# A change to a kernel

A Trainium2 kernel in Tile. Each change is traced through the code before it is run; then its result is given, and at the end why.

## The inputs

From the reference program:

~~~python
D_MODEL = 1024
BATCH = 1
SEQ = 512
DEPTH = 2
MEM_LEN = 256
HEAD_DIM = 64
N_SB_HEADS = 8
N_FOX_HEADS = 8
N_MEM_HEADS = 4
MEM_HEAD_DIM = 128
SB_W = N_SB_HEADS * HEAD_DIM
FOX_W = N_FOX_HEADS * HEAD_DIM
MEM_W = N_MEM_HEADS * MEM_HEAD_DIM
N_BRANCH = 3
IN_W = 3 * SB_W + 3 * FOX_W + N_FOX_HEADS + MEM_W
D_FF = ((8 * D_MODEL // 3 + 127) // 128) * 128
Q_BLOCK = 128
RMS_EPS = 1e-6
kernel_name = 'hybrid_sb_fox_mem_macaron'
_drawn_inputs = setup_inputs
def setup_inputs(seed: int = 0) -> dict:
    key = jax.random.key(seed)
    ks = jax.random.split(key, 32)
    L = DEPTH
    def w(k, shape, fan_in):
        return jax.random.normal(k, shape, jnp.float32) * (fan_in ** -0.5)
    def gain(k, shape):
        return 1.0 + 0.05 * jax.random.normal(k, shape, jnp.float32)
    return {
        'x': jax.random.normal(ks[0], (BATCH, SEQ, D_MODEL), jnp.float32),
        'mem': jax.random.normal(ks[1], (BATCH, MEM_LEN, D_MODEL), jnp.float32),
        'ffn1_pre_g': gain(ks[2], (L, D_MODEL)),
        'ffn1_post_g': gain(ks[3], (L, D_MODEL)),
        'ffn1_w_gate': w(ks[4], (L, D_MODEL, D_FF), D_MODEL),
        'ffn1_w_up': w(ks[5], (L, D_MODEL, D_FF), D_MODEL),
        'ffn1_w_down': w(ks[6], (L, D_FF, D_MODEL), D_FF),
        'mix_pre_g': gain(ks[7], (L, D_MODEL)),
        'mix_post_g': gain(ks[8], (L, D_MODEL)),
        'w_in': w(ks[9], (L, D_MODEL, IN_W), D_MODEL),
        'b_forget': 2.0 + 0.5 * jax.random.normal(ks[10], (L, N_FOX_HEADS), jnp.float32),
        'mem_norm_g': gain(ks[11], (D_MODEL,)),
        'w_mem_kv': w(ks[12], (L, D_MODEL, 2 * MEM_W), D_MODEL),
        'w_gate': w(ks[13], (L, D_MODEL, N_BRANCH * D_MODEL), D_MODEL),
        'b_gate': 0.02 * jax.random.normal(ks[14], (L, N_BRANCH * D_MODEL), jnp.float32),
        'w_br_sb': w(ks[15], (L, SB_W, D_MODEL), SB_W),
        'w_br_fox': w(ks[16], (L, FOX_W, D_MODEL), FOX_W),
        'w_br_mem': w(ks[17], (L, MEM_W, D_MODEL), MEM_W),
        'w_out': w(ks[18], (L, D_MODEL, D_MODEL), D_MODEL),
        'ffn2_pre_g': gain(ks[19], (L, D_MODEL)),
        'ffn2_post_g': gain(ks[20], (L, D_MODEL)),
        'ffn2_w_gate': w(ks[21], (L, D_MODEL, D_FF), D_MODEL),
        'ffn2_w_up': w(ks[22], (L, D_MODEL, D_FF), D_MODEL),
        'ffn2_w_down': w(ks[23], (L, D_FF, D_MODEL), D_FF),
    }
def setup_inputs(seed=0):
    import zlib
    import numpy as np
    out = dict(_drawn_inputs(seed))
    spreads = {}
    factors = {'mem_norm_g': 5.854, 'b_gate': 7.169}
    for name, (base, spread) in spreads.items():
        noise = np.random.default_rng([zlib.crc32(name.encode()), seed]).standard_normal(out[name].shape)
        drawn = base * np.exp(spread * noise) if base else spread * noise
        out[name] = __import__('jax').numpy.asarray(drawn.astype(out[name].dtype))
    for name, factor in factors.items():
        out[name] = (out[name] * factor).astype(out[name].dtype)
    return out
~~~

## The kernel

This version passes the check below. Parts that the changes do not touch are left out, as marked.

~~~python
import math
from contextlib import ExitStack
import concourse.bass as bass
import concourse.tile as tile
from concourse import mybir
from concourse.masks import make_identity
from concourse._compat import with_exitstack
F32 = mybir.dt.float32
F32R = mybir.dt.float32r
BF16 = mybir.dt.bfloat16
AF = mybir.ActivationFunctionType
ALU = mybir.AluOpType
AX = mybir.AxisListType
PSUM = bass.MemoryType.PSUM
P = 128
EPS = 1e-6
@with_exitstack
def kernel_body(
    ctx: ExitStack,
    tc: tile.TileContext,
    x: bass.AP,
    mem: bass.AP,
# ... lines 23 to 45 left out
):
    nc = tc.nc
    _, S, D = x.shape
    M = mem.shape[1]
    L = w_in.shape[0]
    NT = S // P
    ND = D // P
    MT = M // P
    HD = 64
    NP = 4
    NH = 8
    HEAD_ROWS = ((slice(0, HD), slice(HD, P), 0), (slice(HD, P), slice(0, HD), 1))
    NMH = 4
    FF_CHUNKS = (6, 8, 8)
    TRI = (0, 512, 896, 1152)
    TRIW = 1408
    QLO = (0, 128, 256, 256)
    cst = ctx.enter_context(tc.tile_pool(name="cst", bufs=1))
    sb = ctx.enter_context(tc.tile_pool(name="sb", bufs=1))
    ps = ctx.enter_context(tc.tile_pool(name="ps", bufs=1, space=PSUM))
    nc.scalar.preload_act_table_set("natural_log_exp_and_others")
    ident = cst.tile([P, P], F32, name="ident")
    make_identity(nc, ident)
    ident16 = cst.tile([P, P], BF16, name="ident16")
    mean_w = cst.tile([P, P], F32, name="mean_w")
    nc.vector.memset(mean_w[:], 1.0 / D)
    eps_t = cst.tile([P, 1], F32, name="eps_t")
    nc.vector.memset(eps_t[:], EPS)
    one_t = cst.tile([P, 1], F32, name="one_t")
    nc.vector.memset(one_t[:], 1.0)
    negones = cst.tile([P, P], F32R, name="negones")
    negtri = cst.tile([P, P], F32R, name="negtri")
    causal16 = cst.tile([P, P], BF16, name="causal16")
    strict16 = cst.tile([P, P], BF16, name="strict16")
    sel = cst.tile([104, NH], F32R, name="sel")
    def tmp(name):
        return sb.tile([P, S], F32, tag="f32t", bufs=5, name=name)
    BUFS = {"u": 4, "v": 6, "q": 2, "k": 2, "o": 8, "tri": 2, "raw": 2, "rs": 1, "wh": 4, "wl": 4, "f": 4}
    def stile(shape, tag, name, dt=F32R):
        return sb.tile(shape, dt, tag=tag, bufs=BUFS[tag], name=name)
    def blk(tag, name):
        return stile([P, 2, S], tag, name)
    def pbank(tag, name):
        return ps.tile([P, S], F32, tag=tag, bufs=4, name=name)
    gain_srcs = (ffn1_pre_g, ffn1_post_g, mix_pre_g, mix_post_g, ffn2_pre_g, ffn2_post_g)
    LD = L * ND
    gains = cst.tile([P, 6, L, ND], F32, name="gains")
    memg = cst.tile([P, ND], F32, name="memg")
    nbgate = cst.tile([P, L, 3 * ND], F32, name="nbgate")
    bfor = cst.tile([104, L], F32, name="bfor")
    vec0 = cst.tile([LD, P], F32, name="vec0")
    nc.sync.dma_start(vec0[:], gain_srcs[0].rearrange("l (d p) -> (l d) p", p=P))
    def first_gain():
        pt = pbank("z", "vec0_t")
        nc.tensor.transpose(pt[:, 0:LD], vec0[:], ident[0:LD, 0:LD])
        nc.scalar.copy(gains[:, 0].rearrange("p l d -> p (l d)"), pt[:, 0:LD])
# ... lines 102 to 117 left out
    def more_constants():
        nc.vector.tensor_copy(ident16[:], ident[:])
        t0 = tmp("c0")
        nc.vector.memset(t0[:, :P], -1.0)
        nc.vector.tensor_copy(negones[:], t0[:, :P])
        nc.gpsimd.affine_select(out=t0[:, P:2 * P], in_=t0[:, :P], pattern=[[-1, P]], compare_op=ALU.is_ge,
                                fill=0.0, base=0, channel_multiplier=1)
        nc.vector.tensor_copy(negtri[:], t0[:, P:2 * P])
        nc.vector.memset(t0[:, 2 * P:3 * P], 0.0)
        nc.gpsimd.affine_select(out=t0[:, 3 * P:], in_=t0[:, 2 * P:3 * P], pattern=[[-1, P]], compare_op=ALU.is_ge,
                                fill=-1e30, base=0, channel_multiplier=1)
        nc.vector.tensor_copy(causal16[:], t0[:, 3 * P:])
        nc.gpsimd.affine_select(out=t0[:, 3 * P:], in_=t0[:, 2 * P:3 * P], pattern=[[1, P]], compare_op=ALU.is_gt,
                                fill=-1e30, base=0, channel_multiplier=-1)
        nc.vector.tensor_copy(strict16[:], t0[:, 3 * P:])
        t1 = tmp("c1")
        nc.vector.memset(t1[:104, :8], 0.0)
        for c in (0, 32, 64, 96):
            nc.vector.tensor_scalar(t1[c:c + 8, :8], ident[c:c + 8, c:c + 8], -1.0, None, ALU.mult)
        nc.vector.tensor_copy(sel[:], t1[:104, :8])
        nc.vector.memset(bfor[:], 0.0)
        with nc.allow_non_contiguous_dma(reason="small vectors"):
            for c in (0, 32, 64, 96):
                nc.gpsimd.dma_start(bfor[c:c + 8, :], b_forget.rearrange("l h -> h l"))
    HALVES = (slice(0, S // 2), slice(S // 2, S))
    FULL = slice(0, S)
    def halves_of(c):
        return [h for h in HALVES if c.start <= h.start < c.stop]
    def split(h_ap, l_ap, src, scale=None):
        if scale is None:
            nc.scalar.copy(h_ap, src)
            nc.vector.tensor_tensor(l_ap, src, h_ap.bitcast(F32), ALU.subtract)
        else:
            nc.scalar.activation(h_ap, src, AF.Copy, scale=scale)
            nc.vector.scalar_tensor_tensor(l_ap, src, scale, h_ap.bitcast(F32), ALU.mult, ALU.subtract)
    def log1p_exp(t, z, bias=0.0):
        nc.scalar.activation(t, z, AF.Exp, bias=bias)
        nc.vector.tensor_scalar(t, t, 2.0 ** 62, None, ALU.min)
        nc.scalar.activation(t, t, AF.Ln, bias=one_t[:t.shape[0]])
    def sigmoid_neg(t, z, bias):
        log1p_exp(t, z, bias=bias)
        nc.vector.scalar_tensor_tensor(t, z, bias, t, ALU.add, ALU.max)
        nc.scalar.activation(t, t, AF.Exp, scale=-1.0)
    def mm3(pt, lh, ll, rh, rl, start, stop, free=False):
        nc.tensor.matmul(pt, lh, rh, start=start, stop=False, skip_group_check=free)
        nc.tensor.matmul(pt, lh, rl, start=False, stop=False, skip_group_check=free)
        nc.tensor.matmul(pt, ll, rh, start=False, stop=stop, skip_group_check=free)
    def gemm(pt, units, m, act, ks=None):
        last = sum(un.nk for un in units) - 1
        for un in units:
            for k in range(un.nk):
                kk = un.k0 + k
                if ks is not None and kk not in ks:
                    continue
                c = slice(m * P, (m + 1) * P)
                ah, al = act(kk)
                mm3(pt, un.h[:, k, c], un.l[:, k, c], ah, al, kk == 0, kk == last)
                yield 3 * pt.shape[1] * PE_US
    def pair_act(ts):
        return lambda k, c=FULL: (ts[k // 2][:, k % 2, 0, c], ts[k // 2][:, k % 2, 1, c])
    def list_act(ts):
        return lambda k, c=FULL: (ts[k][:, 0, c], ts[k][:, 1, c])
    PE_US = 1 / 2370.0
    class Unit:
        def __init__(self, src, k0, nk, c0, ncol, name, scale=None):
            self.src, self.k0, self.nk, self.c0, self.ncol, self.name, self.scale = src, k0, nk, c0, ncol, name, scale
            self.h = None
        def load(self):
            if self.h is not None:
                return
            shape = [P, self.nk, self.ncol]
            raw = stile(shape, "raw", "raw_" + self.name, F32)
            nc.sync.dma_start(raw[:], self.src[self.k0 * P:(self.k0 + self.nk) * P, self.c0:self.c0 + self.ncol]
                              .rearrange("(k p) c -> p k c", p=P))
            self.h = stile(shape, "wh", "wh_" + self.name)
            self.l = stile(shape, "wl", "wl_" + self.name)
            split(self.h[:], self.l[:], raw[:], scale=self.scale)
    def wpair(src, ktiles, c0, name, scale=None):
        return [Unit(src, k, min(4, ktiles - k), c0, 256, f"{name}_{k}", scale) for k in range(0, ktiles, 4)]
    class Queue:
        AHEAD = 4
        def __init__(self):
            self.jobs, self.at, self.gen, self.hold = [], 0, None, False
        def add(self, units, run):
            self.jobs.append((units, run))
            return len(self.jobs)
        def step(self, limit):
            while True:
                if self.gen is None:
                    if self.at >= limit:
                        return None
                    for un in self.jobs[self.at][0]:
                        un.load()
                    if not self.hold:
                        self.load_ahead()
                    self.gen = self.jobs[self.at][1]()
                for us_ in self.gen:
                    return us_
                self.gen = None
                self.at += 1
        def load_ahead(self):
            ahead, i = 0, self.at + 1
            while i < len(self.jobs) and ahead < self.AHEAD:
                for un in self.jobs[i][0]:
                    un.load()
                    ahead += 1
                i += 1
            self.hold = False
        def until(self, n):
            while self.step(n) is not None:
                pass
        def weave(self, chain, limit):
            t = 0.0
            for kind, us_ in chain:
                if kind == "pe":
                    t += us_
                    continue
                if kind == "load":
                    self.load_ahead()
                    continue
                ready = t + us_
                while t < ready:
                    dt = self.step(limit)
                    t = ready if dt is None else t + dt
    Q = Queue()
    def newton_rstd(r, nt, ms):
        nc.scalar.activation(r, ms, AF.Ln, bias=eps_t[:])
        nc.scalar.activation(r, r, AF.Exp, scale=-0.5)
        nc.vector.scalar_tensor_tensor(nt, ms, EPS, r, ALU.add, ALU.mult)
        nc.vector.scalar_tensor_tensor(nt, nt, -0.5, r, ALU.mult, ALU.mult)
        nc.vector.scalar_tensor_tensor(r, nt, 1.5, r, ALU.add, ALU.mult)
    class Norm:
        def __init__(self, name, tag=None):
            self.name, self.last = name, {}
            self.acc = stile([P, S], tag, "acc_" + name, F32) if tag else tmp("acc_" + name)
        def square(self, d, src, c):
            if d == 0:
                nc.scalar.square(self.acc[:, c], src)
                return
            sq = tmp(f"sq_{self.name}_{d}_{c.start}")
            nc.scalar.square(sq[:, c], src)
            self.accumulate(d, sq[:, c], c)
        def square2(self, i, src, c):
            n = c.stop - c.start
            sq = tmp(f"sq_{self.name}_{i}_{c.start}")
            s2 = sq[:, :2 * n].rearrange("p (e q) -> p e q", e=2)
            nc.scalar.square(s2, src)
            if i == 0:
                nc.gpsimd.tensor_tensor(self.acc[:, c], s2[:, 0], s2[:, 1], ALU.add)
            else:
                for e in range(2):
                    self.accumulate(2 * i + e, s2[:, e], c)
        def accumulate(self, d, sq, c):
            if d == ND - 1:
                self.last[c.start] = sq
            else:
                nc.gpsimd.tensor_tensor(self.acc[:, c], self.acc[:, c], sq, ALU.add)
        def rstd(self, c):
            pt = pbank("z", f"ms_{self.name}_{c.start}")
            nc.tensor.matmul(pt[:, c], mean_w[:], self.acc[:, c], start=True, stop=False)
            nc.tensor.matmul(pt[:, c], mean_w[:], self.last[c.start], start=False, stop=True)
            r = self.acc[:, c]
            newton_rstd(r, tmp(f"nt_{self.name}_{c.start}")[:, c], pt[:, c])
            return r.unsqueeze(1).broadcast_to([P, 2, c.stop - c.start])
    hT = []
    hsave = nc.dram_tensor("hsave", (ND // 2, P, 2, S), F32, kind="Internal").ap()
    def new_h(name):
        hT[:] = [stile([P, 2, S], "o", f"h{name}_{i}", F32) for i in range(ND // 2)]
    def new_f(name):
        return [stile([P, 2, S], "f", f"{name}_{i}", F32) for i in range(ND // 2)]
    class Sub:
        def __init__(self, name, g_post, g_pre, deferred=False):
            self.name, self.g_post, self.g_pre, self.deferred = name, g_post, g_pre, deferred
            self.us, self.turned = [], {}
        def begin(self):
            self.fs, self.nrm = new_f("f" + self.name), Norm("f" + self.name)
        def gained(self, d, c):
            f = self.fs[d // 2][:, d % 2]
            for h in halves_of(c):
                self.nrm.square(d, f[:, h], h)
            nc.scalar.activation(f[:, c], f[:, c], AF.Copy, scale=self.g_post[:, d:d + 1])
        def alloc(self):
            if not self.us:
                self.nxt = Norm("h" + self.name, "rs" if self.deferred else None)
                self.us = [stile([P, 2, 2, S], "u", f"us_{self.name}_{i}") for i in range(ND // 2)]
        def pre_h(self, i, c):
            for e in range(2):
                nc.scalar.activation(self.us[i][:, e, 0, c], hT[i][:, e, c], AF.Copy,
                                     scale=self.g_pre[:, 2 * i + e:2 * i + e + 1])
        def pre_l(self, i, c):
            for e in range(2):
                nc.vector.scalar_tensor_tensor(self.us[i][:, e, 1, c], hT[i][:, e, c],
                                               self.g_pre[:, 2 * i + e:2 * i + e + 1],
                                               self.us[i][:, e, 0, c].bitcast(F32), ALU.mult, ALU.subtract)
        def residual(self, c):
            r = self.nrm.rstd(c)
            for i in range(ND // 2):
                f, h = self.fs[i][:, :, c], hT[i][:, :, c]
                nc.vector.tensor_tensor(f, f, r, ALU.mult)
                nc.vector.tensor_tensor(h, h, f, ALU.add)
                if self.deferred:
                    self.pre_h(i, c)
                    if i > 0:
                        self.pre_l(i - 1, c)
                else:
                    self.nxt.square2(i, h, c)
                    for e in range(2):
                        nc.scalar.activation(f[:, e], h[:, e], AF.Copy, scale=self.g_pre[:, 2 * i + e:2 * i + e + 1])
            if self.deferred:
                self.pre_l(ND // 2 - 1, c)
                for i in range(ND // 2):
                    self.nxt.square2(i, hT[i][:, :, c], c)
        def normed(self, c):
            r = self.nxt.rstd(c)
            for i in range(ND // 2):
                f = self.fs[i][:, :, c]
                nc.vector.tensor_tensor(f, f, r, ALU.mult)
                split(self.us[i][:, :, 0, c], self.us[i][:, :, 1, c], f)
        def token_h(self):
            self.hs = [stile([P, D], "v", f"hs{t}", F32) for t in range(NT)]
            for t in range(NT):
                for hf in range(2):
                    self.turn(hT, t, hf)
                    (nc.scalar.copy if hf else nc.vector.tensor_copy)(self.hs[t][:, hf * S:(hf + 1) * S], self.turned.pop((t, hf))[:])
                    yield 0.45
        def turn(self, src, t, hf):
            pt = self.turned[t, hf] = pbank("z", f"tt{t}_{hf}")
            for e in range(4):
                nc.tensor.transpose(pt[:, e * P:(e + 1) * P], src[2 * hf + e // 2][:, e % 2, t * P:(t + 1) * P], ident[:])
        def finish(self, c):
            tiles = range(c.start // P, c.stop // P)
            yield ("wait", W_RSTD)
            if c == HALVES[0]:
                for t in tiles:
                    self.turn(self.fs, t, 0)
            n = len(tiles)
            pt = pbank("z", f"ms_out{c.start}")
            for i, t in enumerate(tiles):
                for k, sq in enumerate((self.nrm.acc[:, c], self.nrm.last[c.start])):
                    nc.tensor.matmul(pt[:, i:i + 1], sq[:, i * P:(i + 1) * P], mean_w[:, 0:1],
                                     start=(i == 0 and k == 0), stop=(i == n - 1 and k == 1))
            st = sb.tile([P, 2 * n], F32, tag="st4", bufs=4, name=f"rst{c.start}")
            r, nt = st[:, :n], st[:, n:]
            newton_rstd(r, nt, pt[:, :n])
            for hf in range(2):
                for t in tiles:
                    if (t, hf) not in self.turned:
                        self.turn(self.fs, t, hf)
            yield ("pe", 1.5)
            for hf in range(2):
                for i, t in enumerate(tiles):
                    o = self.hs[t][:, hf * S:(hf + 1) * S]
                    nc.vector.scalar_tensor_tensor(o, self.turned.pop((t, hf))[:], r[:, i:i + 1], o, ALU.mult, ALU.add)
                    nc.sync.dma_start(out[0, t * P:(t + 1) * P, hf * S:(hf + 1) * S], o)
            if c == HALVES[0]:
                yield ("wait", 5.0)
                for t in range(c.stop // P, NT):
                    self.turn(self.fs, t, 0)
                yield ("pe", 0.9)
        def factors(self):
            yield ("wait", W_DF0)
            self.nxt.rstd(HALVES[0])
            yield ("pe", 0.9)
            yield ("wait", W_DF1)
            self.nxt.rstd(HALVES[1])
            yield ("pe", 0.9)
        def chain(self, c):
            self.alloc()
            Q.hold = True
            yield ("wait", W_RSTD)
            self.residual(c)
            yield ("load", 0)
            yield ("pe", 0.9)
            if self.deferred:
                if c == HALVES[0]:
                    yield ("wait", W_DF)
                else:
                    yield from self.factors()
                return
            yield ("wait", W_RES)
            self.normed(c)
            yield ("pe", 0.9)
            yield ("wait", W_U)
    W_DF, W_DF0, W_DF1 = 9.0, 4.0, 12.0
    W_RSTD, W_RES, W_U = 2.0, 8.0, 2.5
    def ffn(l, src, wg, wu, wd, dst, name, aside=None):
        hid, st = {}, {}
        tags = ["q"] * 2 + ["k"] * 2 + ["o"] * 4 + ["v"] * 2
        act = lambda k, c=FULL: pair_act(src.us)(k, c)
        def hidden(f, pg, pu):
            s, r = tmp(f"s{name}_{f}"), src.nxt.acc
            nc.vector.tensor_tensor(s[:], pg[:], r[:], ALU.mult)
            nc.scalar.activation(s[:], s[:], AF.Silu)
            nc.vector.tensor_tensor(s[:], pu[:], s[:], ALU.mult)
            nc.gpsimd.tensor_tensor(s[:], s[:], r[:], ALU.mult)
            hid[f] = blk(tags[f % len(tags)], f"hid{name}_{f}")
            split(hid[f][:, 0], hid[f][:, 1], s[:])
            if f == sum(FF_CHUNKS) - 1:
                tc.keep_in_program_order(nc.scalar.preload_act_table_set("natural_log_exp_and_others"))
        def halved(f, ug, uu, half):
            if half == 0:
                st["p"] = [pbank("mm", f"p{x}{name}_{f + m}") for x in "gu" for m in range(2)]
            c = HALVES[half]
            for i, pt in enumerate(st["p"]):
                yield from gemm(pt[:, c], (ug, uu)[i // 2], i % 2, lambda k: act(k, c))
            if half == 1:
                for m in range(2):
                    hidden(f + m, st["p"][m], st["p"][2 + m])
        def gates(f, ug):
            st[f] = [pbank("mm", f"pg{name}_{f + m}") for m in range(2)]
            for m in range(2):
                yield from gemm(st[f][m][:], ug, m, act)
        def ups(f, uu):
            for m in range(2):
                pu = pbank("mm", f"pu{name}_{f + m}")
                yield from gemm(pu[:], uu, m, act)
                hidden(f + m, st[f][m], pu)
        def down_out(ci, d, pt, c):
            if ci == 0 and d == 0:
                dst.begin()
            f = dst.fs[d // 2][:, d % 2, c]
            if ci == 0:
                nc.scalar.copy(f, pt[:, c])
            else:
                nc.vector.tensor_tensor(f, f, pt[:, c], ALU.add)
            if ci == len(FF_CHUNKS) - 1:
                dst.gained(d, c)
        f0, marks = 0, {}
        for ci, nch in enumerate(FF_CHUNKS):
            for f in range(f0, f0 + nch, 2):
                ug = wpair(wg[l], ND, f * P, f"g{name}_{f}")
                uu = wpair(wu[l], ND, f * P, f"u{name}_{f}")
                if f == 0:
                    marks["first_a"] = Q.add(ug + uu, lambda ug=ug, uu=uu: halved(0, ug, uu, 0))
                    marks["first_b"] = Q.add([], lambda ug=ug, uu=uu: halved(0, ug, uu, 1))
                else:
                    Q.add(ug, lambda f=f, ug=ug: gates(f, ug))
                    Q.add(uu, lambda f=f, uu=uu: ups(f, uu))
            if ci == 0 and name == "a0":
                Q.add([], vectors)
            if aside is not None and ci == len(FF_CHUNKS) - 1:
                Q.add([], aside)
            hact = lambda k, c=FULL, f0=f0: (hid[f0 + k][:, 0, c], hid[f0 + k][:, 1, c])
            down(wd[l, f0 * P:(f0 + nch) * P], nch, hact, lambda d, pt, c, ci=ci: down_out(ci, d, pt, c),
                 f"d{name}_{ci}", marks if ci == len(FF_CHUNKS) - 1 else None)
            f0 += nch
        return marks
    def down(w, ktiles, act, emit, name, marks=None, slow_k=None):
        st = {}
        def group(dp, un):
            for m in range(2):
                d = 2 * dp + m
                pt = pbank("mm", f"p{name}_{d}")
                yield from gemm(pt[:], un, m, act)
                emit(d, pt, FULL)
        def late(uns, half):
            if half == 0:
                st["p"] = [pbank("mm", f"p{name}_{ND // 2 + i}") for i in range(4)]
            c = HALVES[half]
            for i, pt in enumerate(st["p"]):
                yield from gemm(pt[:, c], uns[i // 2], i % 2, lambda k: act(k, c))
                emit(ND // 2 + i, pt, c)
        def slow(uns):
            pts = [pbank("mm", f"p{name}_{i}") for i in range(4)]
            for ks in (range(slow_k), range(slow_k, ktiles)):
                for i, pt in enumerate(pts):
                    yield from gemm(pt[:], uns[i // 2], i % 2, act, ks)
                    if ks.stop == ktiles:
                        emit(i, pt, FULL)
        uns = [wpair(w, ktiles, dp * 256, f"{name}_{dp}") for dp in range(ND // 2)]
        if slow_k is not None:
            Q.add(uns[0] + uns[1], lambda: slow(uns[:2]))
        for dp in range(2 if slow_k is not None else 0, 2 if marks is not None else ND // 2):
            Q.add(uns[dp], lambda dp=dp: group(dp, uns[dp]))
        if marks is not None:
            marks["late_a"] = Q.add(uns[2] + uns[3], lambda: late(uns[2:], 0))
            marks["late_b"] = Q.add([], lambda: late(uns[2:], 1))
    mem_rstd = cst.tile([P, MT, 2], F32, name="mem_rstd")
    def mem_norm(l, mn):
        mn[:] = [stile([P, ND, M], "tri", f"mn{l}_{i}") for i in range(2)]
        raws = []
        for t in range(MT):
            raw = stile([P, D], "v", f"mraw{l}_{t}", F32)
            nc.sync.dma_start(raw[:], mem[0, t * P:(t + 1) * P, :])
            if l == 0:
                ss = mem_rstd[:, t]
                nc.scalar.activation(mn[t][:, 0:D // M], raw[:].rearrange("p (a b) -> p a b", b=M), AF.Square,
                                     accum_out=ss[:, 0:1])
                nc.vector.tensor_scalar(ss[:, 0:1], ss[:, 0:1], 1.0 / D, EPS, ALU.mult, ALU.add)
                nc.scalar.activation(ss[:, 1:2], ss[:, 0:1], AF.Ln)
                nc.scalar.activation(ss[:, 1:2], ss[:, 1:2], AF.Exp, scale=-0.5)
                nc.vector.tensor_scalar(ss[:, 0:1], ss[:, 0:1], ss[:, 1:2], None, ALU.mult)
                nc.vector.tensor_scalar(ss[:, 0:1], ss[:, 0:1], ss[:, 1:2], None, ALU.mult)
                nc.vector.tensor_scalar(ss[:, 0:1], ss[:, 0:1], -0.5, 1.5, ALU.mult, ALU.add)
                nc.vector.tensor_scalar(ss[:, 1:2], ss[:, 1:2], ss[:, 0:1], None, ALU.mult)
            nc.vector.tensor_scalar(raw[:], raw[:], mem_rstd[:, t, 1:2], None, ALU.mult)
            raws.append(raw)
        yield 0.0
        for i in range(ND // 2):
            pt = pbank("z", f"mt{l}_{i}")
            for j in range(2):
                for t in range(MT):
                    nc.tensor.transpose(pt[:, j * M + t * P:j * M + (t + 1) * P],
                                        raws[t][:, (2 * i + j) * P:(2 * i + j + 1) * P], ident[:])
            for j in range(2):
                d = 2 * i + j
                src = pt[:, j * M:(j + 1) * M]
                nc.scalar.activation(mn[0][:, d], src, AF.Copy, scale=memg[:, d:d + 1])
                nc.vector.scalar_tensor_tensor(mn[1][:, d], src, memg[:, d:d + 1],
                                               mn[0][:, d].bitcast(F32), ALU.mult, ALU.subtract)
            yield 0.45
    def mem_kv(l, mn, ks, vs):
        mact = lambda k: (mn[0][:, k], mn[1][:, k])
        def keys(c, un):
            kt = stile([P, 2, 2, M], "v", f"mk{l}_{c}")
            for m in range(2):
                pt = pbank("mm", f"pmk{l}_{c}_{m}")
                yield from gemm(pt[:, :M], un, m, mact)
                split(kt[:, 0, m], kt[:, 1, m], pt[:, :M])
            ks.append(kt)
        def values(c, un):
            vt = stile([P, 2, MT, 256], "v", f"mv{l}_{c}")
            pt = yield from vproj(un, mact, range(MT), f"pmv{l}_{c}")
            split(vt[:, 0].rearrange("p t c -> p (t c)"), vt[:, 1].rearrange("p t c -> p (t c)"), pt[:])
            vs.append(vt)
        for c in range(2):
            un = wpair(w_mem_kv[l], ND, c * 256, f"mk{l}_{c}")
            Q.add(un, lambda c=c, un=un: keys(c, un))
        for c in range(2):
            un = wpair(w_mem_kv[l], ND, 512 + c * 256, f"mv{l}_{c}")
            last = Q.add(un, lambda c=c, un=un: values(c, un))
        return last
# ... lines 550 to 563 left out
    def tri_tile(name):
        t = stile([P, 2, TRIW], "tri", name)
        nc.gpsimd.memset(t[:, :, TRI[3]:TRI[3] + P].bitcast(F32), 0.0)
        return t
    def attend(pv, j, vts, pj, tri, ot, name):
        r, rl, _ = HEAD_ROWS[j]
        for kt in range(NT):
            lo = QLO[kt]
            v = vts[kt // 2][:, 2 * (kt % 2) + pj, 2 * j:2 * j + 2, :].rearrange("p e c -> p (e c)")
            for part in range(2):
                nc.tensor.matmul(pv[:, lo:], v, tri[:, part, TRI[kt]:TRI[kt] + S - lo], start=(kt == 0 and part == 0),
                                 stop=(kt == NT - 1 and part == 1), skip_group_check=True)
        s = tmp("s" + name)
        nc.scalar.copy(s[r], pv[rl])
        nc.vector.tensor_tensor(s[r], pv[r], s[r], ALU.add)
        split(ot[r, 0], ot[r, 1], s[r])
    def stick_head(q, k, vts, pj, j, ot, name):
# ... lines 581 to 603 left out
        yield ("pe", 1.5)
        yield ("wait", W_SB0)
        wt = tri_tile("w" + name)
        for kt in order:
# ... lines 608 to 623 left out
        yield ("pe", 2.0)
        yield ("wait", W_SB1)
        attend(pbank("mm", "pv" + name), j, vts, pj, wt, ot, name)
        yield ("pe", 1.2)
    def fox_head(q, k, vts, pj, j, hd, cs, ot, name):
# ... lines 629 to 631 left out
        for i in range(NT):
# ... lines 633 to 640 left out
            st = sb.tile([P, 2], F32, tag="st", bufs=8, name=f"st{name}_{i}")
# ... lines 642 to 647 left out
        yield ("pe", 2.6)
        yield ("wait", W_FX0)
        tri = tri_tile("pt" + name)
        for kt in range(NT):
# ... lines 652 to 657 left out
        yield ("pe", 1.1)
        yield ("wait", W_FX1)
        attend(pbank("mm", "pv" + name), j, vts, pj, tri, ot, name)
        yield ("pe", 1.2)
    def mem_head(q, ks, vs, hd, ot, name):
        scale = P ** -0.5
        pts = []
        for i2 in range(NT // 2):
# ... lines 666 to 672 left out
            st = sb.tile([P, 4], F32, tag="st4", bufs=4, name=f"st{name}_{i2}")
            p = tmp(f"p{name}_{i2}")
            nc.vector.tensor_reduce(st[:, 0:2], pz[:].rearrange("p (e m) -> p e m", e=2), AX.X, ALU.max, negate=True)
            nc.vector.tensor_scalar(st[:, 0:2], st[:, 0:2], scale, None, ALU.mult)
            for e in range(2):
                c = slice(e * M, (e + 1) * M)
                nc.scalar.activation(p[:, c], pz[:, c], AF.Exp, bias=st[:, e:e + 1], scale=scale,
                                     accum_out=st[:, 2 + e:3 + e])
            nc.vector.reciprocal(st[:, 2:4], st[:, 2:4])
# ... lines 682 to 684 left out
            pts.append(p)
        yield ("pe", 1.3)
        yield ("wait", W_MM0)
        tri = stile([P, 2, TRIW], "tri", "pt" + name)
        for kt in range(MT):
            pt = pbank("z", f"pt{name}_{kt}")
# ... lines 691 to 693 left out
            c = slice(kt * S, (kt + 1) * S)
            split(tri[:, 0, c], tri[:, 1, c], pt[:])
        yield ("pe", 0.9)
        yield ("wait", W_MM1)
        pv = pbank("mm", "pv" + name)
        for kt in range(MT):
            c = slice(kt * S, (kt + 1) * S)
            vc = slice((hd % 2) * P, (hd % 2 + 1) * P)
            v = vs[hd // 2]
            mm3(pv[:], v[:, 0, kt, vc], v[:, 1, kt, vc], tri[:, 0, c], tri[:, 1, c], kt == 0, kt == MT - 1)
        split(ot[:, 0], ot[:, 1], pv[:])
        yield ("pe", 1.3)
    W_SB0, W_SB1 = 7.0, 7.0
    W_FX0, W_FX1 = 6.0, 5.0
    W_MM0, W_MM1 = 4.0, 3.5
    def forget_cumsum(l, act, holder):
        raw = sb.tile([P, ND, NH], F32, tag="wfr", bufs=1, name=f"wfr{l}")
        with nc.allow_non_contiguous_dma(reason="eight columns"):
            nc.sync.dma_start(raw[:], w_in[l, :, 3072:3080].rearrange("(k p) c -> p k c", p=P))
        wf = [stile([P, ND, 104], "v", f"wf{l}_{i}") for i in range(2)]
        for i in range(2):
            nc.vector.memset(wf[i][:].bitcast(F32), 0.0)
        for c in (0, 32, 64, 96):
            split(wf[0][:, :, c:c + 8], wf[1][:, :, c:c + 8], raw[:])
        pt = pbank("mm", f"pfl{l}")
        for k in range(ND):
            mm3(pt[:104], wf[0][:, k], wf[1][:, k], *act(k), k == 0, k == ND - 1)
            yield 3 * S * PE_US
        a, b = tmp(f"fa{l}"), tmp(f"fb{l}")
        nc.vector.tensor_scalar(b[:104], pt[:104], bfor[:, l:l + 1], -1.0, ALU.add, ALU.mult)
        log1p_exp(a[:104], b[:104])
        nc.vector.tensor_tensor(a[:104], b[:104], a[:104], ALU.max)
        nc.vector.tensor_tensor_scan(b[:104], one_t[:104].broadcast_to([104, S]), a[:104], 0.0, ALU.mult, ALU.subtract)
        cs = sb.tile([104, S], F32R, tag="cs", bufs=1, name=f"cs{l}")
        nc.vector.tensor_copy(cs[:], b[:104])
        for c in (32, 96):
            nc.vector.tensor_tensor(cs[c:c + 8], b[c:c + 8], cs[c:c + 8].bitcast(F32), ALU.subtract)
        holder["cs"] = cs
    def mixing(l, src, ks, vs, dst):
        act = lambda k, c=FULL: pair_act(src.us)(k, c)
        st, marks = {}, {}
        def q_mem(uns, half):
            if half == 0:
                st["p"] = [pbank("mm", f"pqm{l}_{i}") for i in range(NMH)]
            c = HALVES[half]
            for i, pt in enumerate(st["p"]):
                yield from gemm(pt[:, c], uns[i // 2], i % 2, lambda k: act(k, c))
            if half == 1:
                st["qm"] = [blk("qk"[i % 2], f"qm{l}_{i}") for i in range(NMH)]
                for i in range(NMH):
                    split(st["qm"][i][:, 0], st["qm"][i][:, 1], st["p"][i][:])
        def v_half(br, c, un):
            for i in range(NT // 2):
                vt = stile([P, 4, 4, HD], "v", f"v{l}_{br}_{c}_{i}")
                st.setdefault(("v", br, c), []).append(vt)
                pt = yield from vproj(un, act, (2 * i, 2 * i + 1), f"pv{l}_{br}_{c}_{i}")
                split(vt[:, :, 0:4:3, :], vt[:, :, 1:3, :], pt[:].rearrange("p (a e c) -> p a e c", a=4, e=2))
        def proj(key, un, scale):
            nm = f"{key[0]}{l}_{key[1]}_{key[2]}"
            pt = pbank("mm", "p" + nm)
            yield from gemm(pt[:], [un], 0, act)
            if key[0] == "q":
                t = st[key] = blk("q", nm)
                for r, ro, j in HEAD_ROWS:
                    split(t[r, j], t[ro, j], pt[r], scale=scale)
            else:
                t = st[key] = stile([P, 3, S], "k", nm)
# ... lines 761 to 763 left out
        def project(br, p):
            base = br * 1536
            if p % 2 == 0:
                un = wpair(w_in[l], ND, base + 1024 + p * P, f"v{l}_{br}_{p}")
                Q.add(un, lambda: v_half(br, p // 2, un))
            for x, off, scale in (("q", 0, 0.125), ("k", 512, None)):
                un1 = Unit(w_in[l], 0, ND, base + off + p * P, P, f"{x}{l}_{br}_{p}")
                marks[br, p] = Q.add([un1], lambda x=x, un1=un1, scale=scale: proj((x, br, p), un1, scale))
# ... lines 772 to 810 left out
        def out_emit(d, pt, c):
            if d == 0:
                dst.begin()
                new_h(f"m{l}")
                for i in range(ND // 2):
                    nc.sync.dma_start(hT[i][:], hsave[i])
            nc.scalar.copy(dst.fs[d // 2][:, d % 2, c], pt[:, c])
            dst.gained(d, c)
        down(w_out[l], ND, lambda k, c=FULL: list_act(st["ms"])(k, c), out_emit, f"wo{l}", marks, slow_k=6)
        def run():
# ... lines 821 to 824 left out
            def mems():
                gens = [mem_head(st["qm"][i], ks, vs, i, st["o", 2][i], f"m{l}_{i}") for i in range(NMH)]
                def part(g):
                    for kind, us_ in g:
                        yield (kind, us_)
                        if kind == "wait":
                            return
                yield from part(gens[0])
                for i in range(NMH):
                    if i + 1 < NMH:
                        yield from ((k_, u_) for k_, u_ in part(gens[i + 1]) if k_ == "pe")
                    yield from gens[i]
            Q.weave(mems(), marks[0, 0])
            for br in range(2):
                st["o", br] = [blk("o", f"o{l}_{br}_{p}") for p in range(NP)]
                for p in range(NP):
                    Q.until(marks[br, p])
                    q, k = st.pop(("q", br, p)), st.pop(("k", br, p))
                    vt = st["v", br, p // 2]
                    for j in range(2):
                        nm = f"{'sf'[br]}{l}_{p}_{j}"
                        ot = st["o", br][p]
                        if br == 0:
                            head = stick_head(q, k, vt, p % 2, j, ot, nm)
                        else:
                            head = fox_head(q, k, vt, p % 2, j, 2 * p + j, st["cs"], ot, nm)
                        Q.weave(head, marks["m", br, p])
                Q.until(marks["m", br, NP - 1])
        marks["run"] = run
        return marks
    LAYERS = range(L)
    kvs = [([], []) for _ in LAYERS]
    subs = [Sub("x", None, gains[:, 0, 0], True)]
    for l in LAYERS:
        subs.append(Sub(f"a{l}", gains[:, 1, l], gains[:, 2, l]))
        subs.append(Sub(f"b{l}", gains[:, 3, l], gains[:, 4, l], True))
        subs.append(Sub(f"c{l}", gains[:, 5, l], gains[:, 0, l + 1] if l < L - 1 else None, l < L - 1))
    def start(sub, half):
        c = HALVES[half]
        for t in range(2 * half, 2 * half + 2):
            ts_ = slice(t * P, (t + 1) * P)
            for hf in range(2):
                pt = pbank("z", f"xt{t}_{hf}")
                for e in range(4):
                    d = 4 * hf + e
                    nc.tensor.transpose(pt[:, e * P:(e + 1) * P], xraw[t][:, d * P:(d + 1) * P], ident[:])
                for i in range(2):
                    nc.vector.tensor_copy(hT[2 * hf + i][:, :, ts_],
                                          pt[:, i * 256:(i + 1) * 256].rearrange("p (e q) -> p e q", e=2))
            yield ("pe", 0.9)
        if half == 0:
            first_gain()
        for i in range(ND // 2):
            sub.pre_h(i, c)
            sub.pre_l(i, c)
        for i in range(ND // 2):
            sub.nxt.square2(i, hT[i][:, :, c], c)
        if half == 1:
            yield from sub.factors()
    def boundary(sub, before, now, after):
        Q.until(before["late_a"])
        Q.weave(sub.chain(HALVES[0]), now)
        Q.until(before["late_b"])
        Q.weave(sub.chain(HALVES[1]), after)
    new_h("x")
    subs[0].alloc()
    xraw = [stile([P, D], "v", f"xraw{t}", F32) for t in range(NT)]
    mc = None
    for l in LAYERS:
        i, mn = 3 * l, []
        ma = ffn(l, subs[i], ffn1_w_gate, ffn1_w_up, ffn1_w_down, subs[i + 1], f"a{l}",
                 lambda l=l, mn=mn: mem_norm(l, mn))
        kv_end = mem_kv(l, mn, *kvs[l])
        mb = mixing(l, subs[i + 1], *kvs[l], subs[i + 2])
        if l == 0:
            for half in range(2):
                for t in range(2 * half, 2 * half + 2):
                    nc.sync.dma_start(xraw[t][:], x[0, t * P:(t + 1) * P, :])
                for un in Q.jobs[0][0][2 * half:2 * half + 2]:
                    un.load()
                Q.weave(start(subs[0], half), ma["first_b"])
            more_constants()
        else:
            boundary(subs[i], mc, mc["late_b"], ma["first_b"])
        boundary(subs[i + 1], ma, kv_end, mb["first_a"])
        mb["run"]()
        mc = ffn(l, subs[i + 2], ffn2_w_gate, ffn2_w_up, ffn2_w_down, subs[i + 3], f"c{l}",
                 subs[i + 3].token_h if l == L - 1 else None)
        boundary(subs[i + 2], mb, mb["late_b"], mc["first_b"])
    Q.until(mc["late_a"])
    Q.weave(subs[-1].finish(HALVES[0]), mc["late_b"])
    Q.until(mc["late_b"])
    for step in subs[-1].finish(HALVES[1]):
        pass
_INS = ['x', 'mem', 'ffn1_pre_g', 'ffn1_post_g', 'ffn1_w_gate', 'ffn1_w_up', 'ffn1_w_down',
        'mix_pre_g', 'mix_post_g', 'w_in', 'b_forget', 'mem_norm_g', 'w_mem_kv', 'w_gate', 'b_gate',
        'w_br_sb', 'w_br_fox', 'w_br_mem', 'w_out',
        'ffn2_pre_g', 'ffn2_post_g', 'ffn2_w_gate', 'ffn2_w_up', 'ffn2_w_down']
def kernel(**inputs):
    import numpy as _np
    import concourse.bacc as _bacc
    from concourse.bass_utils import run_bass_kernel_spmd as _run
    nc = _bacc.Bacc("TRN2", target_bir_lowering=False, num_devices=1)
    arrays, args = {}, []
    for name in _INS:
        a = _np.ascontiguousarray(inputs[name])
        arrays[f"in_{name}_dram"] = a
        args.append(nc.dram_tensor(f"in_{name}_dram", a.shape, mybir.dt.from_np(a.dtype), kind="ExternalInput").ap())
    args.append(nc.dram_tensor("out_0_dram", (1, 512, 1024), F32, kind="ExternalOutput").ap())
    with tile.TileContext(nc) as tc:
        kernel_body(tc, *args)
    r = _run(nc, [arrays], core_ids=[0])
    return r.results[0]["out_0_dram"]
~~~

## The check

Each version is built for the chip and then run in the instruction-level simulator with its race detector on. The run must end, and the outputs must be finite and agree with the reference within bounds. A version can fail by a data race, a semaphore race, a deadlock, NaN or inf, wrong values, a read of memory that it has not written, or a refusal by the build. The simulator fills memory that was never written with NaN and refuses most reads of bytes that still belong to an earlier tile. Tile gives a tile its slot at its first write; tiles of one tag take their slots in the order in which the code first writes them, while other ready work may be reordered; a deadlock over slots is found when the kernel is built.

## Change 1, to the kernel above

~~~diff
--- before.py
+++ after.py
@@ -180,6 +180,7 @@
     PE_US = 1 / 2370.0
     class Unit:
         def __init__(self, src, k0, nk, c0, ncol, name, scale=None):
+            self.tags = ("wh", "wl")
             self.src, self.k0, self.nk, self.c0, self.ncol, self.name, self.scale = src, k0, nk, c0, ncol, name, scale
             self.h = None
         def load(self):
@@ -189,9 +190,13 @@
             raw = stile(shape, "raw", "raw_" + self.name, F32)
             nc.sync.dma_start(raw[:], self.src[self.k0 * P:(self.k0 + self.nk) * P, self.c0:self.c0 + self.ncol]
                               .rearrange("(k p) c -> p k c", p=P))
-            self.h = stile(shape, "wh", "wh_" + self.name)
-            self.l = stile(shape, "wl", "wl_" + self.name)
-            split(self.h[:], self.l[:], raw[:], scale=self.scale)
+            if isinstance(self.tags, str):
+                both = stile([P, 2] + shape[1:], self.tags, "w_" + self.name)
+                self.h, self.l = both[:, 0], both[:, 1]
+            else:
+                self.h = stile(shape, self.tags[0], "wh_" + self.name)[:]
+                self.l = stile(shape, self.tags[1], "wl_" + self.name)[:]
+            split(self.h, self.l, raw[:], scale=self.scale)
     def wpair(src, ktiles, c0, name, scale=None):
         return [Unit(src, k, min(4, ktiles - k), c0, 256, f"{name}_{k}", scale) for k in range(0, ktiles, 4)]
     class Queue:
@@ -215,9 +220,9 @@
                     return us_
                 self.gen = None
                 self.at += 1
-        def load_ahead(self):
+        def load_ahead(self, n=AHEAD):
             ahead, i = 0, self.at + 1
-            while i < len(self.jobs) and ahead < self.AHEAD:
+            while i < len(self.jobs) and ahead < n:
                 for un in self.jobs[i][0]:
                     un.load()
                     ahead += 1
@@ -233,7 +238,7 @@
                     t += us_
                     continue
                 if kind == "load":
-                    self.load_ahead()
+                    self.load_ahead(us_)
                     continue
                 ready = t + us_
                 while t < ready:
@@ -311,6 +316,8 @@
                                                self.us[i][:, e, 0, c].bitcast(F32), ALU.mult, ALU.subtract)
         def residual(self, c):
             r = self.nrm.rstd(c)
+            yield ("pe", 0.9)
+            yield ("wait", W_R0)
             for i in range(ND // 2):
                 f, h = self.fs[i][:, :, c], hT[i][:, :, c]
                 nc.vector.tensor_tensor(f, f, r, ALU.mult)
@@ -319,20 +326,25 @@
                     self.pre_h(i, c)
                     if i > 0:
                         self.pre_l(i - 1, c)
+                        self.nxt.square2(i - 1, hT[i - 1][:, :, c], c)
                 else:
                     self.nxt.square2(i, h, c)
                     for e in range(2):
                         nc.scalar.activation(f[:, e], h[:, e], AF.Copy, scale=self.g_pre[:, 2 * i + e:2 * i + e + 1])
+                yield ("wait", W_PAIR)
             if self.deferred:
-                self.pre_l(ND // 2 - 1, c)
-                for i in range(ND // 2):
-                    self.nxt.square2(i, hT[i][:, :, c], c)
+                i = ND // 2 - 1
+                self.pre_l(i, c)
+                self.nxt.square2(i, hT[i][:, :, c], c)
         def normed(self, c):
             r = self.nxt.rstd(c)
+            yield ("pe", 0.9)
+            yield ("wait", W_N0)
             for i in range(ND // 2):
                 f = self.fs[i][:, :, c]
                 nc.vector.tensor_tensor(f, f, r, ALU.mult)
                 split(self.us[i][:, :, 0, c], self.us[i][:, :, 1, c], f)
+                yield ("wait", W_NPAIR)
         def token_h(self):
             self.hs = [stile([P, D], "v", f"hs{t}", F32) for t in range(NT)]
             for t in range(NT):
@@ -385,22 +397,21 @@
             self.alloc()
             Q.hold = True
             yield ("wait", W_RSTD)
-            self.residual(c)
-            yield ("load", 0)
-            yield ("pe", 0.9)
+            yield from self.residual(c)
             if self.deferred:
                 if c == HALVES[0]:
                     yield ("wait", W_DF)
                 else:
                     yield from self.factors()
+                    yield ("load", 2)
                 return
+            yield ("load", 4)
             yield ("wait", W_RES)
-            self.normed(c)
-            yield ("pe", 0.9)
-            yield ("wait", W_U)
-    W_DF, W_DF0, W_DF1 = 9.0, 4.0, 12.0
-    W_RSTD, W_RES, W_U = 2.0, 8.0, 2.5
-    def ffn(l, src, wg, wu, wd, dst, name, aside=None):
+            yield from self.normed(c)
+    W_DF, W_DF0, W_DF1 = 0.0, 0.0, 4.0
+    W_R0, W_PAIR, W_N0, W_NPAIR = 1.5, 2.2, 1.5, 1.3
+    W_RSTD, W_RES = 2.0, 2.0
+    def ffn(l, src, wg, wu, wd, dst, name, spare, aside=None):
         hid, st = {}, {}
         tags = ["q"] * 2 + ["k"] * 2 + ["o"] * 4 + ["v"] * 2
         act = lambda k, c=FULL: pair_act(src.us)(k, c)
@@ -448,6 +459,9 @@
                 ug = wpair(wg[l], ND, f * P, f"g{name}_{f}")
                 uu = wpair(wu[l], ND, f * P, f"u{name}_{f}")
                 if f == 0:
+                    marks["early"] = ug + uu
+                    for un, tags in zip(ug + uu, ("tri", "tri", (spare, spare), (spare, spare))):
+                        un.tags = tags
                     marks["first_a"] = Q.add(ug + uu, lambda ug=ug, uu=uu: halved(0, ug, uu, 0))
                     marks["first_b"] = Q.add([], lambda ug=ug, uu=uu: halved(0, ug, uu, 1))
                 else:
@@ -881,7 +895,10 @@
             sub.nxt.square2(i, hT[i][:, :, c], c)
         if half == 1:
             yield from sub.factors()
-    def boundary(sub, before, now, after):
+    def boundary(sub, before, now, after, early=()):
+        Q.until(before["late_a"] - 1)
+        for un in early:
+            un.load()
         Q.until(before["late_a"])
         Q.weave(sub.chain(HALVES[0]), now)
         Q.until(before["late_b"])
@@ -892,7 +909,7 @@
     mc = None
     for l in LAYERS:
         i, mn = 3 * l, []
-        ma = ffn(l, subs[i], ffn1_w_gate, ffn1_w_up, ffn1_w_down, subs[i + 1], f"a{l}",
+        ma = ffn(l, subs[i], ffn1_w_gate, ffn1_w_up, ffn1_w_down, subs[i + 1], f"a{l}", "v",
                  lambda l=l, mn=mn: mem_norm(l, mn))
         kv_end = mem_kv(l, mn, *kvs[l])
         mb = mixing(l, subs[i + 1], *kvs[l], subs[i + 2])
@@ -905,12 +922,12 @@
                 Q.weave(start(subs[0], half), ma["first_b"])
             more_constants()
         else:
-            boundary(subs[i], mc, mc["late_b"], ma["first_b"])
+            boundary(subs[i], mc, mc["late_b"], ma["first_b"], ma["early"])
         boundary(subs[i + 1], ma, kv_end, mb["first_a"])
         mb["run"]()
-        mc = ffn(l, subs[i + 2], ffn2_w_gate, ffn2_w_up, ffn2_w_down, subs[i + 3], f"c{l}",
+        mc = ffn(l, subs[i + 2], ffn2_w_gate, ffn2_w_up, ffn2_w_down, subs[i + 3], f"c{l}", "o",
                  subs[i + 3].token_h if l == L - 1 else None)
-        boundary(subs[i + 2], mb, mb["late_b"], mc["first_b"])
+        boundary(subs[i + 2], mb, mb["late_b"], mc["first_b"], mc["early"])
     Q.until(mc["late_a"])
     Q.weave(subs[-1].finish(HALVES[0]), mc["late_b"])
     Q.until(mc["late_b"])
~~~

### Trace

1. Hunks in the diff's order.
 - `Unit.__init__`: adds `self.tags = ("wh", "wl")`.
 - `Unit.load`: with a string tag, one tile `[P, 2] + shape[1:]` is cut into `both[:, 0]` and `both[:, 1]`; otherwise two tiles take the tags in the tuple. `self.h` and `self.l` become APs.
 - `load_ahead(self, n=AHEAD)`, and `weave` passes `us_` as the count.
 - `residual` and `normed` become generators with waits; in the deferred case `square2` moves into the pair loop.
 - `chain`: `yield from` both of them, with `("load", 2)` and `("load", 4)` moved later.
 - Wait constants change; `ffn` gains the parameter `spare`.
 - `ffn`, at f == 0: `marks["early"]`, and a `for un, tags in zip(...)` loop gives the four first units the tags "tri", "tri", (spare, spare), (spare, spare).
 - `boundary`: loads the `early` units one job before `late_a`.
 - Call sites: spare is "v" for a-type FFNs and "o" for c-type ones; `early` is passed for layer 1's a and for both c's.

2. Shapes in `load`. For the units of `wpair` at f == 0, shape is [128, 4, 256]. With "tri", `both` is [128, 2, 4, 256], which is 8192 bytes a partition. A "tri" slot already holds `[P, 2, TRIW]`, 2·1408·4 = 11264 bytes, so no slot grows. With "v", each of h and l is 4·256·4 = 4096 bytes, equal to `xraw` [P, 1024] fp32; the same holds for "o" and `[P, 2, S]`. `gemm` indexes `un.h[:, k, c]` on an AP of three dims, and `split` calls `h_ap.bitcast(F32)` on an AP, as it did on `self.h[:]`. The shapes hold.

3. Are the new names resolved? `AHEAD` in `n=AHEAD` is read in the class body after `AHEAD = 4`, which is legal. `W_R0`, `W_PAIR`, `W_N0` and `W_NPAIR` are locals of `kernel_body`, assigned before any chain runs. `W_U` is gone along with its only printed use. `start` calls `sub.factors()`, which is unchanged. Nothing is unbound among the printed lines.

4. Generators. `residual` and `normed` are driven only by `yield from` in `chain`. In the deferred path with i = 0, `pre_h(0)` runs; at i = 1, `pre_h(1)`, `pre_l(0)`, `square2(0)`; at i = 3, `pre_h(3)`, `pre_l(2)`, `square2(2)`; after the loop, `pre_l(3)` and `square2(3)`. Every pair is squared once and in order, so `acc` starts at i = 0 and `last` is set at i = 3, before `factors()` reads it. `normed` runs i = 0..3 on `fs` and `us`, as before. That question is answered by the order of the loop.

5. The first layer's early units. Queue job 0 holds `ug + uu`, four units. In half 0, `xraw[0]` and `xraw[1]` take two "v" slots and ug's two units take both "tri" slots. In half 1, `xraw[2]` and `xraw[3]` take two more, uu's first unit takes slots 5 and 6, and its second needs two of `xraw[0]` and `xraw[1]`. Those are read by half 0's transposes, which stand earlier and need nothing from uu; `start` half 0 was woven before. With "v": 6, this placement can proceed.

6. Scope of `tags` in `ffn`. At the head of `ffn` stands `tags = ["q"] * 2 + ["k"] * 2 + ["o"] * 4 + ["v"] * 2`. The added line `for un, tags in zip(ug + uu, ("tri", "tri", (spare, spare), (spare, spare)))` is in the same function body, not in a nested one. A Python for loop rebinds its target in the enclosing function, so the list is overwritten. Is the list read afterwards? `hidden` has `hid[f] = blk(tags[f % len(tags)], f"hid{name}_{f}")`. `hidden` is a closure, and runs from queue jobs after `ffn` has returned, so it sees the last value bound.

7. The last value. `wpair(wg[l], ND, ...)` with ND = 8 gives `range(0, 8, 4)`, two units; likewise uu. The zip has four trips: "tri", "tri", (spare, spare), (spare, spare). The f == 0 branch runs once. For a0, `tags` ends as ("v", "v"), length 2. So `tags[f % 2]` is "v" for every f, and all 22 hidden tiles go to "v" rather than the intended 2 q, 2 k, 4 o, 2 v rotation of ten.

8. Run a0 by hand. Chunk 0 has 6 tiles, f = 0..5. `hid[0]` is written at the end of `first_b`, after uu's units have been read by the gemms there, so their slots free. Tiles 0..5 fill the six "v" slots. The chunk 0 `down` jobs read all six, and need no further "v" tile, so they complete and free the slots.

9. Chunk 1 has nch = 8, f = 6..13. `gates` and `ups` for f = 6, 8 and 10 write hid 6..11 into the six slots. The `ups` job for f = 12 calls `hidden(12, ...)`, whose `split` is the first write of `hid[12]` and needs a seventh slot. `BUFS["v"]` is 6.

10. Can hid 6 free first? Its readers are the `down` matmuls of chunk 1: `hact` reads `hid[f0 + k]` for k = 0..7 with f0 = 6, for each of the eight output tiles d. The group for d = 0 reads hid 6 at k = 0 and ends by reading hid 13 at k = 7. The later groups d = 1..7 each read hid 6 too, on the PE after that group. So the release of hid 6 needs matmuls that follow reads of hid 12 and 13, whose writes need the release of hid 6. For any of hid 6..11 the same holds, because the last group reads each after the d = 0 group. The PE issues matmuls in program order; the Trainium skill says MATMULs start and complete in program order, so a reader in group d = 1 cannot overtake. The cycle has no exit.

11. The cycle does not depend on scheduling: eight tiles have to be live at once in six slots. It is also found at build, before any value is computed. The c-type FFNs with "o" (8 slots) rebind as well, holding eight hidden tiles there beside any `hT` users of "o", but a0's chunk 1 comes sooner.

12. Remaining places. `boundary` loads early units at `late_a - 1`, after the job that precedes `late_a`; in a c-to-a boundary these need four "v" slots and two "tri", and in a b-to-c boundary four "o". Whether they compete with live tiles there is moot, since it lies after a0. Lines of `mixing` and `run` are partly left out and decide nothing here. The list of tags and `BUFS`, both printed, carry the finding.

13. Weighing. The generator rewrite, the shapes and the layer 0 early loads raise no fault. The rebinding of `tags` is certain on every schedule: in a0, chunk 1, `hid[12]` waits for a "v" slot held by hid 6..11, whose last readers stand behind matmuls that need `hid[12]`. The forecast is a slot deadlock reported when the kernel is built.

Verdict before the run: it deadlocks (chance of passing: 3 in 100).

### Result

The version deadlocked.

~~~text
DeadlockException: Deadlock detected!
Tile wfr1_14028 (needed by I-14029, InstDMACopy from kernel.py::726) is waiting for a slot of tag 'wfr' of pool 'sb' (bufs=1); all of that tag's slots are held by wfr0_3545.
Tile hida0_12_1563 (needed by I-1564, InstTensorCopy from kernel.py::148) is waiting for a slot of tag 'v' of pool 'sb' (bufs=6); all of that tag's slots are held by hida0_10_1423, hida0_11_1456, hida0_6_1143, hida0_7_1176, hida0_8_1283, hida0_9_1316.
Tile wh_da0_1_3_0_1665 (needed by I-1667, InstTensorCopy from kernel.py::148) is waiting for a slot of tag 'wh' of pool 'sb' (bufs=4); all of that tag's slots are held by wh_da0_1_0_4_1467, wh_da0_1_1_4_1529, wh_da0_1_2_0_1601, wh_da0_1_2_4_1607.
Tile pda0_1_4_1739 (needed by I-1740, InstMatmult from kernel.py::162) is waiting for a slot of tag 'mm' of pool 'ps' (bufs=4); all of that tag's slots are held by pda0_1_0_1611, pda0_1_1_1637, pda0_1_2_1675, pda0_1_3_1701.
Tile raw_ga0_14_0_1727 (needed by I-1728, InstDMACopy from kernel.py::191) is waiting for a slot of tag 'raw' of pool 'sb' (bufs=2); all of that tag's slots are held by raw_da0_1_3_0_1663, raw_da0_1_3_4_1669.
If the tiles on a line above must be live at the same time, raise bufs= for their tag or give some of them another tag.
  line 951, in kernel: with tile.TileContext(nc) as tc:
~~~

## Trying a fix

Steps 6 to 10 found it: hida0_12 waits for tag v, whose six slots hida0_6 to hida0_11 hold. The zip target needs its own name. Beyond it, residual's last wait precedes pre_l(3); 40 gemm steps let first_b read unwritten us, so pre_l must precede the wait.

~~~diff
--- before.py
+++ after.py
@@ -332,9 +332,8 @@
                     for e in range(2):
                         nc.scalar.activation(f[:, e], h[:, e], AF.Copy, scale=self.g_pre[:, 2 * i + e:2 * i + e + 1])
+                if self.deferred and i == ND // 2 - 1:
+                    self.pre_l(i, c)
+                    self.nxt.square2(i, hT[i][:, :, c], c)
                 yield ("wait", W_PAIR)
-            if self.deferred:
-                i = ND // 2 - 1
-                self.pre_l(i, c)
-                self.nxt.square2(i, hT[i][:, :, c], c)
         def normed(self, c):
             r = self.nxt.rstd(c)
@@ -461,6 +460,6 @@
                 if f == 0:
                     marks["early"] = ug + uu
-                    for un, tags in zip(ug + uu, ("tri", "tri", (spare, spare), (spare, spare))):
-                        un.tags = tags
+                    for un, slots in zip(ug + uu, ("tri", "tri", (spare, spare), (spare, spare))):
+                        un.tags = slots
                     marks["first_a"] = Q.add(ug + uu, lambda ug=ug, uu=uu: halved(0, ug, uu, 0))
                     marks["first_b"] = Q.add([], lambda ug=ug, uu=uu: halved(0, ug, uu, 1))
~~~

The ten-tag rotation returns, so a0 chunk 1 needs two v slots. Without the second edit, waits of 7, 5 and four times 7 steps make 40 against 32 in first_a, so first_b would reach k = 6 and 7 before pre_l(3). Now the last pair is written after step 33, which reads only pair 0. At c0 to a1, v holds hidden 18 and 19 plus four early tiles: six. The o count beside left-out mixing tiles is the main risk. Chance of passing: 85 in 100.

The patched version passed the check.

The run confirms that the patched version passes; it was not run on a chip. The renaming cures the slot deadlock and adds no order. No run tested the first hunk alone, so the unwritten read rests on the count of steps, not on a result. It keeps each wait and moves only the last pair's `pre_l` and `square2` ahead of one. The forecast's "main risk", the "o" count, was a guess at left-out mixing lines.

## Why change 1 failed

A tag has only `bufs` slots, and a tile keeps its slot until its last reader. `BUFS` gives "v" six slots, and the message lists hid 6 to 11 in them. The cycle closes over a second tag: the first four output groups of `down` hold every "mm" slot and cannot finish without hid 12, while the remaining groups, which need an "mm" slot, must also read hid 6 to 11 before those are released. The lines for wh, raw and wfr are likely consequences.

Before the change nothing printed rebound the list of ten tags, so chunk 1 took two tiles from each of "o", "v", "q" and "k".

The first hunk rests on another rule: `weave` puts queued jobs into the program at each wait, and a read that stands before its write gets nothing from it. Before the change `residual` held no wait, so no queued job was let in among its writes to `us`.

On a chip. The build stops while the instructions are being ordered, so no program exists and nothing reaches a chip.

On a chip. The build stops while the instructions are being ordered, so no program exists and nothing reaches a chip.

The trace in hindsight. The forecast of the trace was right. Steps 6 and 7 decided it, and step 9 named the exact tile.

Step 10, which the try's "Steps 6 to 10 found it" takes in, is false in one reason: "a reader in group d = 1 cannot overtake". The message shows four output groups holding "mm" slots, so later groups had begun before hid 12 existed. What stops the rest is "mm" with four slots against eight groups. TensorE's in-order matmuls do not bind Tile's choice of order at build. Step 13 repeats that reason.

Step 4 checks the order inside `residual` but not the jobs that its new waits let in; by the count of steps that was a fault too, though the deadlock came first and no run showed it. Step 13's statement that the generator rewrite raises no fault is wrong by the same count. Step 11's rebinding in the c-type FFNs is removed by the same renaming. The pass of the patched version settles step 12's doubt about the boundaries for the check.

To carry over. When a change adds a loop variable inside a Python function, check whether its name is already a local that a nested function reads later. Where tiles are meant to rotate over several tags, recount the tiles live at once against the slots of the tag they really get. Where a routine gains waits that run queued jobs, count how far those jobs get and whether they read what the routine has yet to write.
